# A change to a kernel

A Trainium2 kernel in Tile for eight cores. Each change is traced through the code before it is run; then its result is given, and at the end why.

## The inputs

From the reference program:

~~~python
D_MODEL = 2048
BATCH = 1
SEQ = 256
DEPTH = 1
D_CONV = 512
N_CONV_GROUPS = 4
D_ATT = 1024
N_HEADS = 8
HEAD_DIM = 128
D_CFM = 512
N_CFM_GROUPS = 4
D_MIX = D_CONV + D_ATT + D_CFM
D_IN = 3 * D_CONV + 3 * D_ATT + 2 * D_CFM
SHORT_CONV_W = 3
CFM_CONV_W = 31
MOBA_BLOCK = 256
MOBA_TOPK = 3
Q_CHUNK = 64
N_GROUPS = 4
EXPERTS_PER_GROUP = 8
N_EXPERTS = N_GROUPS * EXPERTS_PER_GROUP
TOPK_IN_GROUP = 2
D_EXPERT = 512
ROW_BLOCK = 128
EPS = 1e-6
NEG = -1e30
kernel_name = 'hymba_parallel_conv_moba_conformer_hmoe'
_drawn_inputs = setup_float32
def setup_float32(seed: int = 0) -> dict:
    key = jax.random.key(0)
    ks = jax.random.split(key, 20)
    L, D = DEPTH, D_MODEL
    def nrm(k, shape, scale):
        return jax.random.normal(k, shape, jnp.float32) * scale
    return {
        'x': nrm(ks[0], (BATCH, SEQ, D), 1.0),
        'norm1_g': 1.0 + nrm(ks[1], (L, D), 0.01),
        'w_in': nrm(ks[2], (L, D, D_IN), D ** -0.5),
        'conv_a_w': nrm(ks[3], (L, SHORT_CONV_W, D_CONV), SHORT_CONV_W ** -0.5),
        'conv_c_w': nrm(ks[4], (L, CFM_CONV_W, D_CFM), CFM_CONV_W ** -0.5),
        'conv_c_b': nrm(ks[5], (L, D_CFM), 0.01),
        'ln_c_g': 1.0 + nrm(ks[6], (L, D_CFM), 0.01),
        'ln_c_b': nrm(ks[7], (L, D_CFM), 0.01),
        'w_out': nrm(ks[8], (L, D_MIX, D), D_MIX ** -0.5),
        'norm2_g': 1.0 + nrm(ks[9], (L, D), 0.01),
        'router_g_w': nrm(ks[10], (L, D, N_GROUPS), D ** -0.5),
        'router_g_b': nrm(ks[11], (L, N_GROUPS), 0.01),
        'router_e_w': nrm(ks[12], (L, D, N_EXPERTS), D ** -0.5),
        'router_e_b': nrm(ks[13], (L, N_EXPERTS), 0.01),
        'w_gate': nrm(ks[14], (L, N_EXPERTS, D, D_EXPERT), D ** -0.5),
        'w_up': nrm(ks[15], (L, N_EXPERTS, D, D_EXPERT), D ** -0.5),
        'w_down': nrm(ks[16], (L, N_EXPERTS, D_EXPERT, D), D_EXPERT ** -0.5),
        'final_g': 1.0 + nrm(ks[17], (D,), 0.01),
    }
def setup_float32(seed=0):
    import zlib
    import numpy as np
    out = dict(_drawn_inputs(seed))
    spreads = {}
    factors = {'norm1_g': 2.909,
     'conv_c_b': 3.441,
     'ln_c_g': 14.004,
     'ln_c_b': 49.054,
     'norm2_g': 3.218,
     'router_g_b': 8.883,
     'router_e_b': 19.693,
     'final_g': 180.779}
    for name, (base, spread) in spreads.items():
        noise = np.random.default_rng([zlib.crc32(name.encode()), seed]).standard_normal(out[name].shape)
        drawn = base * np.exp(spread * noise) if base else spread * noise
        out[name] = __import__('jax').numpy.asarray(drawn.astype(out[name].dtype))
    for name, factor in factors.items():
        out[name] = (out[name] * factor).astype(out[name].dtype)
    return out
def setup_inputs():
    return {k: jnp.asarray(v).astype(jnp.bfloat16) for k, v in setup_float32(0).items()}
~~~

## The kernel

This version passes the check below. Parts that the changes do not touch are left out, as marked.

~~~python
import ml_dtypes
import numpy as np
import concourse.bass as bass
from concourse import mybir
from concourse.libnrt import PhysicalAddress, get_dma_mask_from_physical, logical_to_physical_core_id
BF = mybir.dt.bfloat16
F16 = mybir.dt.float16
F32 = mybir.dt.float32
ALU = mybir.AluOpType
ACTF = mybir.ActivationFunctionType
AX = mybir.AxisListType
AXES = ("core_a", "core_b", "hbm")
EPS = 1e-6
C = 64
C0 = 64
NE = 4
NB = 3
def input_shard_spec():
    return {
        "conv_a_w": (None, None, AXES),
        "conv_c_w": (None, None, AXES),
        "conv_c_b": (None, AXES),
        "ln_c_g": (None, AXES),
        "ln_c_b": (None, AXES),
        "w_out": (None, None, AXES),
        "router_g_w": (None, AXES, None),
        "router_e_w": (None, AXES, None),
        "w_gate": (None, AXES, None, None),
        "w_up": (None, AXES, None, None),
        "w_down": (None, AXES, None, None),
    }
def _core_of_rank(arm, rank):
    phys = logical_to_physical_core_id(arm.logical - arm.logical % 8 + rank, arm.node_id_4)
    return PhysicalAddress.from_phys(phys), get_dma_mask_from_physical(arm.pa.phys, phys)
def _consts(nc):
    p = np.arange(128)
    ident = (p[:, None] == p[None, :]).astype(np.float32)
# ... lines 38 to 47 left out
    own = np.zeros((8, 128, 2, 32), np.float32)
# ... lines 49 to 52 left out
    own = own.reshape(8 * 128, 64).astype(ml_dtypes.bfloat16)
    slope = np.zeros((8, 128, 1), np.float32)
    for r in range(8):
        slope[r] = 2.0 ** (-(r + 1))
# ... lines 57 to 60 left out
        nc.inline_tensor(own, name="ktab_own"),
        nc.inline_tensor(slope.reshape(1024, 1), name="ktab_slope"),
    )
def kernel(tc, ins, outs):
    nc = tc.nc
    out = outs[0][0]
    tab_i, tab_b, tab_f, tab_own, tab_slope = _consts(nc)
    sy, act, dve, pool_e, pe = nc.sync, nc.scalar, nc.vector, nc.gpsimd, nc.tensor
    stream = []
    def load(out_ap, in_ap, depth=5):
        i = sy.dma_start(out=out_ap, in_=in_ap)
        if len(stream) >= depth:
            tc.add_manual_dep(
                i.ins,
                stream[-depth].ins.name,
                mybir.DependencyInfo(mybir.DependencyClass.Sync, mybir.DependencyReason.DATA),
                reason="stream depth",
            )
        stream.append(i)
# ... lines 80 to 82 left out
    ):
        st_lg = cst.tile([128, 2, 37], F32, name="lg")
        xn_all = cst.tile([128, 2, 8, 256], BF, name="xn_all")
        identb = cst.tile([128, 128], BF, name="identb")
        tabb = cst.tile([128, 128 + 64 + 2 * C], BF, name="tabb")
        tabf = cst.tile([128, 256], F32, name="tabf")
        own = cst.tile([128, 2, 32], BF, name="own")
        slope = cst.tile([128, 1], F32, name="slope")
        gT2 = cst.tile([128, 16], F32, name="gT2")
        rbias = cst.tile([128, 36], BF, name="rbias")
        tri, sel, iota, iota_all = tabb[:, 0:128], tabb[:, 128:192], tabb[:, 192 : 192 + C], tabb[:, 192 + C : 192 + 2 * C]
        identf, grpf = tabf[:, 0:128], tabf[:, 128:256]
        gf = cst.tile([128, 512], BF, name="gf")
        onesb = cst.tile([128, 128], BF, name="onesb")
        onesf = cst.tile([128, 128], F32, name="onesf")
        act.dma_start(out=identb[:], in_=tab_i[:])
        x_sb = wp.tile([128, 2, 2048], BF, name="x_sb", tag="Xg0")
        xv = ins["x"][0].rearrange("(c p) d -> p c d", p=128)
        for q in range(4):
            load(x_sb[:, :, 512 * q : 512 * q + 512], xv[:, :, 512 * q : 512 * q + 512])
        pid_sp = sy.partition_id()
        pid_dve = dve.partition_id()
        pid_pool = pool_e.partition_id()
        epst = cst.tile([128, 1], F32, name="epst")
        act.preload_act_table_set("natural_log_exp_and_others")
        pool_e.memset(epst[:], EPS)
        pool_e.memset(onesb[:], 1.0)
        def rsqrt(dst, src, scale, part=slice(0, 128)):
            act.activation(dst, src, ACTF.Ln, bias=epst[part], scale=scale)
            act.activation(dst, dst, ACTF.Exp, scale=-0.5)
        pool_e.memset(onesf[:], 1.0)
        def load_expert(e, slot):
            gs = ins["w_gate"][0, e].rearrange("(p k) f -> p k f", p=128)
            us = ins["w_up"][0, e].rearrange("(p k) f -> p k f", p=128)
            ds_ = ins["w_down"][0, e].rearrange("(k p) f -> p k f", p=128)
            gt, dt_ = [], []
            for q in range(4):
                g = wp.tile([128, 4, 2, 512], BF, name="wgu", tag=f"{slot}g{q}")
                gt.append(g)
                for s in range(2):
                    k0 = 4 * q + 2 * s
                    load(g[:, 2 * s : 2 * s + 2, 0, :], gs[:, k0 : k0 + 2])
                    load(g[:, 2 * s : 2 * s + 2, 1, :], us[:, k0 : k0 + 2])
            for q in range(4):
                d = wp.tile([128, 4, 512], BF, name="wd", tag=f"{slot}d{q}")
                dt_.append(d)
                for s in range(2):
                    if e == 3 and q == 3:
                        load(d[:, :, 256 * s : 256 * s + 256], ds_[:, :, 512 * q + 256 * s : 512 * q + 256 * s + 256])
                    else:
                        load(d[:, 2 * s : 2 * s + 2], ds_[:, 2 * s : 2 * s + 2, 512 * q : 512 * q + 512])
            return gt, dt_
        with tc.sbuf_pool(name="pa", bufs=1) as pa, tc.psum_pool(name="psd", bufs=1) as pd, tc.psum_pool(name="psa", bufs=7) as psp:
            def bank():
                return psp.tile([128, 512], F32, name="bk", tag="bk")
            def bankb():
                return psp.tile([128, 1024], BF, name="bkb", tag="bk")
            ln_src = pa.tile([1, 512], F32, name="ln_src")
            ln_dst = pa.tile([8, 512], F32, name="ln_dst")
            ac_src = pa.tile([128, 2, 256], BF, name="ac_src")
            ac_dst = pa.tile([128, 8, 2, 256], BF, name="ac_dst")
            yb_src = pa.tile([128, 256], F16, name="yb_src")
            yb_dst = pa.tile([128, 8, 256], F16, name="yb_dst")
            st_src = pa.tile([128, 2, 37], F32, name="st_src")
            st_dst = pa.tile([128, 8, 2, 37], F32, name="st_dst")
            xn_src = pa.tile([128, 2, 256], BF, name="xn_src")
            cc_ctx = tc.collective(
                replica_groups=[list(range(8))],
                shared_outs=[ln_dst[:], ac_dst[:], yb_dst[:], st_dst[:], xn_all[:]],
                sems=6,
            )
            cc = cc_ctx.__enter__()
            s_ln, s_ya, s_yb, s_st, s_xn, s_yc = cc.sems
            gv = pa.tile([16, 128], BF, name="gv")
            act.dma_start(out=gv[:], in_=ins["norm1_g"][0].rearrange("(k p) -> k p", p=128))
            win = ins["w_in"][0].rearrange("(k p) c -> p k c", p=128)
            w12 = wp.tile([128, 16, 256], BF, name="w12", tag="Xg3")
            wq = wp.tile([128, 16, 128], BF, name="wq", tag="Xd0")
            wk = wp.tile([128, 16, 128], BF, name="wk", tag="Xd1")
            wv = wp.tile([128, 16, 128], BF, name="wv", tag="Xd2")
            wb = wp.tile([128, 16, 64], BF, name="wb", tag="Xd3")
            for dst, off, wid in (
                (w12[:, :, 0:64], 512, 64),
                (w12[:, :, 64:128], 4608, 64),
                (w12[:, :, 128:192], 1024, 64),
                (w12[:, :, 192:256], 5120, 64),
                (wq[:], 1536, 128),
                (wk[:], 2560, 128),
                (wv[:], 3584, 128),
                (wb[:], 0, 64),
            ):
                if off == 1536:
                    sy.dma_start(out=tabf[:], in_=tab_f[:])
                    sy.dma_start(out=slope[:], in_=tab_slope[bass.ds(pid_sp * 128, 128), :])
                if off == 3584:
                    sy.dma_start(out=tabb[:], in_=tab_b[:])
                    sy.dma_start(out=own[:], in_=tab_own[bass.ds(pid_sp * 128, 128), :].rearrange("p (c m) -> p c m", c=2))
                    for j in range(4):
                        sy.dma_start(out=gf[32 * j : 32 * j + 32], in_=ins["final_g"][512 * j : 512 * j + 512].rearrange("(o f) -> o f", o=1).to_broadcast([32, 512]))
                for h in range(2):
                    load(dst[:, 8 * h : 8 * h + 8], win[:, 8 * h : 8 * h + 8, bass.ds(pid_sp * wid + off, wid)])
            cw = pa.tile([31, 128], BF, name="cw")
# ... lines 185 to 187 left out
            cvec = pa.tile([128, 3], BF, name="cvec")
# ... lines 189 to 191 left out
            rw = pa.tile([128, 2, 36], BF, name="rw")
# ... lines 193 to 196 left out
            g2l = pa.tile([128, 18], BF, name="g2l")
# ... lines 198 to 200 left out
            )
            pool_e.dma_start(out=g2l[:, 2:18], in_=ins["norm2_g"][0].rearrange("(p k) -> p k", p=128))
            gT = pa.tile([128, 16], F32, name="gT")
            cwT = pa.tile([128, 31], F32, name="cwT")
            cvf = pa.tile([128, 5], F32, name="cvf")
            R = pa.tile([128, 256], F32, name="R")
            hi = wp.tile([128, 16, 256], BF, name="hi", tag="Xg1")
            lo = wp.tile([128, 16, 256], BF, name="lo", tag="Xg2")
            scr = wp.tile([128, 2048], BF, name="scr", tag="Bd3")
            scr2 = wp.tile([128, 2048], BF, name="scr2", tag="Bd2")
            bias = pa.tile([128, 2, 256], F32, name="bias")
            g2f = pa.tile([128, 2], F32, name="g2f")
            rwg = pa.tile([128, 2, 36], F32, name="rwg")
            xl = pa.tile([128, 2, 256], BF, name="xl")
            xl_flat = xl[:].rearrange("p a b -> p (a b)")
            wac = pa.tile([128, 8, 256], BF, name="wac")
            wyb = pa.tile([128, 8, 256], BF, name="wyb")
# ... lines 218 to 223 left out
            def fpa(name, w=256):
                return pa.tile([128, w], F32, name=name)
            ms = tc.manual_schedule(engines={mybir.EngineType.PE, mybir.EngineType.Activation, mybir.EngineType.DVE, mybir.EngineType.Pool})
            ms.__enter__()
            cbuf = wp.tile([128, 4, 256], F32, name="cbuf", tag="Bd1")
            zbuf = wp.tile([128, 1024], F32, name="zbuf", tag="Bd0")
            zp, dr = zbuf[:, 0:286], zbuf[:, 512:768]
            pT = pa.tile([128, 2, 256], F32, name="pT")
# ... lines 232 to 244 left out
            dps = pd.tile([128, 512], F32, name="dps")
            def warm(n):
                for _ in range(n):
                    pe.matmul(dps[:, 0:128], onesb[:], onesb[:], start=True, stop=True)
            def warm512(n):
                for _ in range(n):
                    pe.matmul(dps[:], onesb[:], xl_flat, start=True, stop=True)
            warm(20)
            gps = bankb()
            pe.transpose(gps[:, 0:16], gv[:], identb[0:16, 0:16])
            dve.tensor_copy(gT[:], gps[:, 0:16])
            p1 = bank()
            def xpose(k):
                xt = bankb()
                for c in range(2):
                    pe.transpose(xt[:, c * 128 : c * 128 + 128], x_sb[:, c, 128 * k : 128 * k + 128], identb[:])
                act.activation(hi[:, k], xt[:, 0:256], ACTF.Copy, scale=gT[:, k : k + 1])
                dve.scalar_tensor_tensor(lo[:, k], xt[:, 0:256], gT[:, k : k + 1], hi[:, k], ALU.mult, ALU.subtract)
            def pstep(ps, w, k, mcols=128):
                pe.matmul(ps[0:mcols, 0:256], w[:, k], hi[:, k], start=(k == 0), stop=False)
                pe.matmul(ps[0:mcols, 0:256], w[:, k], lo[:, k], start=False, stop=(k == 15))
            LAG = 12
            for k in range(16 + LAG):
                if k < 16:
                    xpose(k)
                if k >= LAG:
                    pstep(p1, w12[:, :, 0:128], k - LAG)
            ss = pa.tile([128, 2], F32, name="ss")
            rstd = pa.tile([128, 2], F32, name="rstd")
            rstdq = pa.tile([128, 2], F32, name="rstdq")
            act.activation(scr[:], x_sb[:, 0], ACTF.Square, accum_out=ss[:, 0:1])
            dve.scalar_tensor_tensor(scr2[:], x_sb[:, 1], 1.0, x_sb[:, 1], ALU.mult, ALU.mult, accum_out=ss[:, 1:2])
            rsqrt(rstd[:], ss[:], 1.0 / 2048)
            for c in range(2):
                dve.tensor_scalar(dr[:, 128 * c : 128 * c + 128], identf, rstd[:, c : c + 1], None, ALU.mult)
            dve.tensor_scalar(rstdq[:], rstd[:], 128.0**-0.5, None, ALU.mult)
            dve.tensor_copy(xl[:], x_sb[:, :, bass.ds(pid_dve * 256, 256)])
            p2 = bank()
            for k in range(12):
                pstep(p2, w12[:, :, 128:256], k)
            rps = bank()
            pe.matmul(rps[:, 0:256], onesf[:], dr, start=True, stop=True)
            act.copy(R[:], rps[:, 0:256])
            for k in range(12, 16):
                pstep(p2, w12[:, :, 128:256], k)
            cps = bankb()
            pe.transpose(cps[:, 0:31], cw[:], identb[0:31, 0:31])
            act.copy(cwT[:], cps[:, 0:31])
            t1, t2 = fpa("t1"), fpa("t2")
            dve.tensor_tensor(t1[:], p1[:, 0:256], R[:], ALU.mult)
            dve.tensor_tensor(t2[:], p2[:, 0:256], R[:], ALU.mult)
            hp = slice(64, 128)
            act.preload_act_table_set("sigmoid_and_others")
            act.activation(t2[hp], t2[hp], ACTF.Sigmoid)
            act.preload_act_table_set("natural_log_exp_and_others")
            dve.tensor_tensor(zp[:, 30:286], t1[:], t2[:], ALU.mult)
            pq = bank()
            for k in range(16):
                pstep(pq, wq, k)
            pk = bank()
            for k in range(16):
                pstep(pk, wk, k)
            qT, kT = fpa("qT"), fpa("kT")
            v = pa.tile([128, 2, 128], F32, name="v")
            sc = [bank(), bank()]
            def value(c):
                pv = bank()
                for k in range(16):
                    pe.matmul(pv[:, 0:128], hi[:, k, 128 * c : 128 * c + 128], wv[:, k], start=(k == 0), stop=False)
                    pe.matmul(pv[:, 0:128], lo[:, k, 128 * c : 128 * c + 128], wv[:, k], start=False, stop=(k == 15))
                return pv
            zz = fpa("zz", 512)
            cv = zz[:, 0:256]
            cv2, cv3 = cbuf[:, 0], cbuf[:, 1]
            sm = pa.tile([128, 2, 256], F32, name="sm")
            mx = pa.tile([128, 2, 3], F32, name="mx")
            ND = 21
            act.activation(cv3, zp[:, 0:256], ACTF.Copy, scale=cwT[:, 0:1])
            for j in range(1, 31 - ND):
                pr = cbuf[:, 2 + j % 2]
                act.activation(pr, zp[:, j : j + 256], ACTF.Copy, scale=cwT[:, j : j + 1])
                pool_e.tensor_tensor(cv3, cv3, pr, ALU.add)
                if j == 3:
                    act.copy(qT[:], pq[:, 0:256])
            dve.tensor_scalar(cv, zp[:, 30:286], cwT[:, 30:31], cvf[:, 0:1], ALU.mult, ALU.add)
            dve.tensor_scalar(cv2, zp[:, 29:285], cwT[:, 29:30], None, ALU.mult)
            for i, j in enumerate(range(28, 30 - ND, -1)):
                o = cv2 if i % 2 else cv
                dve.scalar_tensor_tensor(o, zp[:, j : j + 256], cwT[:, j : j + 1], o, ALU.mult, ALU.add)
                if i == 12:
                    dve.tensor_tensor(kT[:], pk[:, 0:256], R[:], ALU.mult)
            dve.tensor_tensor(cv, cv, cv2, ALU.add)
            dve.tensor_tensor(cv, cv, cv3, ALU.add)
            act.activation(zz[hp, 256:512], cv[hp], ACTF.Square)
            eB = load_expert(1, "B")
            pv = [value(0)]
            for c in range(2):
                wdt = 128 * (c + 1)
                pe.matmul(sc[c][:, 0:wdt], qT[:, 128 * c : 128 * c + 128], kT[:, 0:wdt], start=True, stop=True)
            pv.append(value(1))
            lps = bank()
            pe.matmul(lps[0:1, :], onesf[hp, 0:1], zz[hp, :], start=True, stop=True)
            act.copy(ln_src[:], lps[0:1, :])
            n = cc.remote_dma_broadcast_einops(ln_dst[:], ln_src[:], remote_sem=s_ln, repeat="R p f -> S (R p) f")
            cc.wait_inc(s_ln, n, acquire=[ln_dst[:]])
            for c in range(2):
                wdt = 128 * (c + 1)
                s = sm[:, c, 0:wdt]
                dve.scalar_tensor_tensor(s, sc[c][:, 0:wdt], rstdq[:, c : c + 1], bias[:, c, 0:wdt], ALU.mult, ALU.add)
                dve.tensor_reduce(mx[:, c, 0:1], s, AX.X, ALU.max, negate=True)
                act.activation(s, s, ACTF.Exp, bias=mx[:, c, 0:1], accum_out=mx[:, c, 1:2])
            for c in range(2):
                act.activation(v[:, c], pv[c][:, 0:128], ACTF.Copy, scale=rstd[:, c : c + 1])
# ... lines 358 to 362 left out
            p3 = bank()
            def bstep(k):
                pe.matmul(p3[0:64, 0:256], wb[:, k], hi[:, k], start=(k == 0), stop=(k == 15))
                pe.matmul(p3[64:128, 0:256], wb[:, k], lo[:, k], start=(k == 0), stop=(k == 15))
            for k in range(14):
                bstep(k)
            for c in range(2):
                for b in range(c + 1):
                    tp = bank()
                    pe.transpose(tp[:, 0:128], sm[:, c, 128 * b : 128 * b + 128], identf)
                    act.copy(pT[:, b, 128 * c : 128 * c + 128], tp[:, 0:128])
            for k in range(14, 16):
                bstep(k)
            xps = [bank(), bank()]
            for m in range(2):
                for c in range(2):
# ... lines 379 to 387 left out
            var, zc = lw[hp, 0:256], lw[hp, 256:512]
            mean = zz[hp, 256:512]
            act.copy(bg[lo64], p3[hp, 0:256])
            act.activation(mean, lsum[hp, 0:256], ACTF.Copy, scale=1.0 / 512)
            act.copy(yb_src[:], yps[:, 0:256])
            n = cc.remote_dma_broadcast_einops(yb_dst[:], yb_src[:], remote_sem=s_yb, repeat="R p f -> S p R f")
            cc.wait_inc(s_yb, n, acquire=[yb_dst[:]])
            dve.tensor_tensor(var, mean, mean, ALU.mult)
            dve.scalar_tensor_tensor(var, lsum[hp, 256:512], 1.0 / 512, var, ALU.mult, ALU.subtract)
# ... lines 397 to 400 left out
            dve.tensor_tensor(bg[lo64], bg[lo64], p3[lo64, 0:256], ALU.add)
# ... lines 402 to 409 left out
            n = cc.remote_dma_broadcast_einops(ac_dst[hp], ac_src[hp], remote_sem=s_yc, repeat="R p c f -> S p R c f")
            cc.wait_inc(s_yc, n, acquire=[ac_dst[hp]])
            dve.tensor_tensor(ac_src[lo64, 1], yac[lo64], ac_src[lo64, 0], ALU.subtract)
            n = cc.remote_dma_broadcast_einops(ac_dst[lo64], ac_src[lo64], remote_sem=s_ya, repeat="R p c f -> S p R c f")
            cc.wait_inc(s_ya, n, acquire=[ac_dst[lo64]])
            xnT = pa.tile([128, 2, 256], F32, name="xnT")
            for m in range(2):
# ... lines 417 to 438 left out
            n = cc.remote_dma_broadcast_einops(st_dst[:], st_src[:], remote_sem=s_st, repeat="R p c f -> S p R c f")
            cc.wait_inc(s_st, n, acquire=[st_dst[:]])
            n = cc.remote_dma_broadcast_einops(xn_all[:], xn_src[:], remote_sem=s_xn, repeat="R p c f -> S p c R f")
            cc.wait_inc(s_xn, n, acquire=[xn_all[:]])
            warm512(28)
            dve.tensor_reduce(st_lg[:], st_dst[:].rearrange("p r c f -> p c f r"), AX.X, ALU.add)
# ... lines 445 to 450 left out
        ):
            def bank():
                return psp.tile([128, 512], F32, name="bk", tag="bk")
            def bankb():
                return psp.tile([128, 1024], BF, name="bkb", tag="bk")
# ... lines 456 to 459 left out
            rstd2 = cst.tile([128, 2], F32, name="rstd2")
# ... lines 461 to 463 left out
            gm = cst.tile([128, 2, 1], F32, name="gm")
            dve.tensor_reduce(gm[:], lg[:, :, 0:4], AX.X, ALU.max)
            eg = cst.tile([128, 2, 4], F32, name="eg")
            dve.tensor_tensor(eg[:], lg[:, :, 0:4], gm[:].to_broadcast([128, 2, 4]), ALU.subtract)
            pen = cst.tile([128, 2, 4], F32, name="pen")
            dve.tensor_scalar(pen[:], eg[:], 0.0, -1e30, ALU.is_lt, ALU.mult)
            act.activation(eg[:], eg[:], ACTF.Exp)
            le = cst.tile([128, 2, 32], F32, name="le")
            mx8 = cst.tile([128, 2, 8], F32, name="mx8")
# ... lines 473 to 480 left out
            lel = cst.tile([128, 2, NE], F32, name="lel")
            dve.tensor_copy(lel[:], le[:, :, bass.ds(pid_dve * NE, NE)])
            m1 = cst.tile([128, 2, NE], F32, name="m1")
            m2 = cst.tile([128, 2, NE], F32, name="m2")
            A = cst.tile([128, 2, NE], F32, name="A")
            Ab = cst.tile([128, 2, NE], BF, name="Ab")
            G = cst.tile([128, 2, NE], F32, name="G")
# ... lines 488 to 497 left out
            pos = cst.tile([128, 2, NE], F32, name="pos")
# ... lines 499 to 501 left out
            P = pb.tile([128, 2, NE, C], BF, name="P")
            GPd = pb.tile([128, 2, NE, 2, C], BF, name="GPd")
# ... lines 504 to 506 left out
            pg = cst.tile([128, 2, 1], F32, name="pg")
            dve.tensor_reduce(pg[:], eg[:], AX.X, ALU.add)
            e2 = cst.tile([128, 2, 1], F32, name="e2")
            dve.tensor_tensor(e2[:], mx8[:, :, 1:2], mx8[:, :, 0:1], ALU.subtract)
            act.activation(e2[:], e2[:], ACTF.Exp)
            gg = cst.tile([128, 2, 2], F32, name="gg")
# ... lines 513 to 520 left out
            cmax = cst.tile([128, 1], F32, name="cmax")
            cint = cst.tile([128, 1], mybir.dt.int32, name="cint")
            pos_x = cst.tile([128, 2, NB, NE], F32, name="pos_x")
            g_x = cst.tile([128, 2, NB, NE], F32, name="g_x")
# ... lines 525 to 529 left out
            h2T = pb.tile([128, 16, NE, C], BF, name="h2T")
# ... lines 531 to 543 left out
            gpt = pb.tile([128, NE, 256], BF, name="gpt")
# ... lines 545 to 549 left out
            y_sb = pb.tile([128, NE, 4, 256], BF, name="y_sb")
            def activate(gu):
                sg = pb.tile([128, 256], F32, name="sg")
                sl = act.activation(sg[:], gu[:, 0:256], ACTF.Silu)
                hb = pb.tile([128, 256], BF, name="hb")
                dve.tensor_tensor(hb[:], sg[:], gu[:, 256:512], ALU.mult)
                ht = bankb()
                for fi in range(2):
                    pe.transpose(ht[:, 128 * fi : 128 * fi + 128], hb[:, 128 * fi : 128 * fi + 128], identb[:])
                hT = pb.tile([128, 2, 2, C], BF, name="hT")
                dve.tensor_copy(hT[:].rearrange("p a b s -> p (a b s)"), ht[:, 0:256])
                return hT, sl
            def gu_step(gu, lhs, rhs, k):
                for h in range(2):
                    pe.matmul(gu[64 * h : 64 * h + 64, :], lhs, rhs[:, :, 256 * h : 256 * h + 256], start=(k == 0), stop=(k == 15))
            def gate_up_mm(e, gu=None, ks=range(16)):
                wgt, _ = experts[e]
                gu = gu or bank()
                for k in ks:
                    gu_step(gu, h2T[:, k, e], wgt[k // 4][:, k % 4], k)
                return gu
            def down(w, hT, dst, i):
                yp = bank()
                for f in range(4):
                    h, fi = f // 2, f % 2
                    for dh in range(2):
                        pe.matmul(yp[64 * dh : 64 * dh + 64, 0:256], hT[:, fi, h], w[:, f, 256 * dh : 256 * dh + 256], start=(f == 0), stop=(f == 3))
                if i % 2:
                    act.copy(dst, yp[:, 0:256])
                else:
                    dve.tensor_copy(dst, yp[:, 0:256])
            def downs(e, hT):
                for q in range(4):
                    down(experts[e][1][q], hT, y_sb[:, e, q], q)
            fin2 = psf.tile([128, 512], F32, name="fin2")
            def warm(n):
                for _ in range(n):
                    pe.matmul(fin2[0:64, 0:256], onesb[:, 0:64], tabb[:, 0:256], start=True, stop=True, skip_group_check=True)
# ... lines 588 to 591 left out
            extra = wp.tile([128, 2, 2048], BF, name="extra", tag="Bg3")
            pool_e.memset(extra[:], 0.0)
            load_max = nc.values_load(cint[0:1, 0:1], min_val=0, max_val=256, skip_runtime_bounds_check_because="a count of 256 tokens")
            with tc.If(load_max > C0, preferred_fallthrough_block=False):
                with tc.For_i(0, NB, 1) as b, tc.For_i(0, NE, 1) as e:
                    i = b * NE + e
                    sel_x = pb.tile([128, 2, 2], F32, name="sel_x")
                    dve.tensor_copy(sel_x[:, :, 0:1], pos_x[:].rearrange("p c b e -> p c (b e)")[:, :, bass.ds(i, 1)])
                    dve.tensor_copy(sel_x[:, :, 1:2], g_x[:].rearrange("p c b e -> p c (b e)")[:, :, bass.ds(i, 1)])
                    px = pb.tile([128, 2, C], BF, name="px")
                    gx = pb.tile([128, 2, 2, C], BF, name="gx")
# ... lines 603 to 607 left out
                    gxt = pb.tile([128, 256], BF, name="gxt")
# ... lines 609 to 612 left out
                    hx = pb.tile([128, 16, C], BF, name="hx")
# ... lines 614 to 622 left out
                    for k2 in range(8):
                        wx = wp.tile([128, 2, 2, 512], BF, name="wx", tag=f"Bd{k2 % 2}")
# ... lines 625 to 629 left out
                    yx = pb.tile([128, 4, 256], BF, name="yx")
                    for q in range(4):
                        dx = wp.tile([128, 4, 512], BF, name="dx", tag=f"Bd{2 + q % 2}")
# ... lines 633 to 649 left out
            rs_dst = wp.tile([128, 4, 2, 512], BF, name="rs_dst", tag="Bg0")
            rs_src = wp.tile([128, 4, 2, 512], BF, name="rs_src", tag="Bg1")
            fall = wp.tile([128, 8, 512], BF, name="fall", tag="Bg2")
            fo = pb.tile([128, 512], BF, name="fo")
            pool_e.memset(fall[:], 0.0)
            def scatter(banks, es, q, off, w, first):
                for i, e in enumerate(es):
                    for c in range(2):
# ... lines 658 to 671 left out
            ) as cc:
                fin = psf.tile([128, 512], F32, name="fin")
# ... lines 674 to 687 left out
                f1 = pb.tile([128, 1], F32, name="f1")
                f2 = pb.tile([128, 1], F32, name="f2")
                def preacc(q):
                    acc = [bank(), bank()]
                    scatter(acc, range(3), q, 0, 256, (True, True))
                    for dh in range(2):
                        o = extra[:, :, 512 * q + 256 * dh : 512 * q + 256 * dh + 256]
                        dve.tensor_tensor(o, acc[dh][:].rearrange("p (c f) -> p c f", c=2), o, ALU.add)
# ... lines 696 to 702 left out
                fs = pb.tile([128, 512], BF, name="fs")
                fs2 = pb.tile([128, 256], BF, name="fs2")
                fg = pb.tile([128, 512], F32, name="fg")
                pieces = [(q, 0, 512) for q in range(3)] + [(3, 0, 256), (3, 256, 256)]
                def start3(i):
                    q, off, wid = pieces[i]
                    w = wid // 2
                    col = 512 * q + off
                    acc = [bank(), bank()]
                    pe.matmul(acc[0][:, 0 : 2 * w], identb[:], extra[:, :, col : col + w], start=True, stop=True, skip_group_check=True)
                    return acc
                def down3(i, acc):
                    q, off, wid = pieces[i]
                    w = wid // 2
                    wd = experts[3][1][q]
                    yp = bank()
                    for f in range(4):
                        h, fi = f // 2, f % 2
                        for dh in range(2):
                            pe.matmul(
                                yp[64 * dh : 64 * dh + 64, 0:w], hT[:, fi, h], wd[:, f, off + w * dh : off + w * dh + w], start=(f == 0), stop=(f == 3)
                            )
                    dve.tensor_copy(y_sb[:, 3, q, off // 2 : off // 2 + w], yp[:, 0:w])
                def view(t, i):
                    q, off, wid = pieces[i]
                    return t[:, q].rearrange("p c f -> p (c f)")[:, 2 * off : 2 * off + 2 * wid].rearrange("p (c f) -> p c f", c=2)
                def fold(i):
                    j, off, wid = pieces[i]
                    js = slice(32 * j, 32 * j + 32)
# ... lines 732 to 745 left out
                tc.add_manual_dep(
# ... lines 747 to 749 left out
                for i, (q, off, wid) in enumerate(pieces):
# ... lines 751 to 763 left out
                    )
                    cc.wait_inc(cc.sems[i], n, acquire=[dst])
                for i in range(4):
                    fold(i)
# ... lines 768 to 777 left out
                r3 = pb.tile([128, 1], F32, name="r3")
# ... lines 779 to 781 left out
                for arm in tc.SwitchCoreId([mybir.EngineType.Pool]):
# ... lines 783 to 785 left out
                    if rank == 0:
                        total = sum(_core_of_rank(arm, r)[1].bit_count() for r in range(8))
                        cc.wait_inc(cc.sems[5], total, acquire=[fall[:]])
                ov = out.rearrange("(c r a) (j f) -> j c a r f", c=2, r=8, j=4)
                for j in range(4):
# ... lines 791 to 795 left out
~~~

## The check

Each version is built for the chip and then run in the instruction-level simulator with its race detector on. The run must end, and the outputs must be finite and agree with the reference within bounds. A version can fail by a data race, a semaphore race, a deadlock, NaN or inf, wrong values, a read of memory that it has not written, or a refusal by the build. The simulator fills memory that was never written with NaN and refuses most reads of bytes that still belong to an earlier tile. Tile gives a tile its slot at its first write; tiles of one tag take their slots in the order in which the code first writes them, while other ready work may be reordered; a deadlock over slots is found when the kernel is built.

## Change 1, to the kernel above

~~~diff
--- before.py
+++ after.py
@@ -17,6 +17,8 @@
 NB = 3
 def input_shard_spec():
     return {
+        "norm1_g": (None, "hbm"),
+        "w_in": (None, "hbm", None),
         "conv_a_w": (None, None, AXES),
         "conv_c_w": (None, None, AXES),
         "conv_c_b": (None, AXES),
@@ -95,12 +97,18 @@
         gf = cst.tile([128, 512], BF, name="gf")
         onesb = cst.tile([128, 128], BF, name="onesb")
         onesf = cst.tile([128, 128], F32, name="onesf")
+        pid_sp = sy.partition_id()
+        par_sp = pid_sp % 2
         act.dma_start(out=identb[:], in_=tab_i[:])
-        x_sb = wp.tile([128, 2, 2048], BF, name="x_sb", tag="Xg0")
+        act.dma_start(out=tabf[:], in_=tab_f[:])
+        x_sb = wp.tile([128, 2, 1024], BF, name="x_sb", tag="Xg0")
         xv = ins["x"][0].rearrange("(c p) d -> p c d", p=128)
-        for q in range(4):
-            load(x_sb[:, :, 512 * q : 512 * q + 512], xv[:, :, 512 * q : 512 * q + 512])
-        pid_sp = sy.partition_id()
+        for q in range(2):
+            load(x_sb[:, :, 512 * q : 512 * q + 512], xv[:, :, bass.ds(par_sp * 1024 + 512 * q, 512)])
+        pid_pe = pe.partition_id()
+        par_pe = pid_pe % 2
+        pid_act = act.partition_id()
+        par_act = pid_act % 2
         pid_dve = dve.partition_id()
         pid_pool = pool_e.partition_id()
         epst = cst.tile([128, 1], F32, name="epst")
@@ -143,44 +151,54 @@
             ac_dst = pa.tile([128, 8, 2, 256], BF, name="ac_dst")
             yb_src = pa.tile([128, 256], F16, name="yb_src")
             yb_dst = pa.tile([128, 8, 256], F16, name="yb_dst")
+            pd_ = wp.tile([128, 8, 256], F32, name="pair_dst", tag="Xg2")
+            ps_ = wp.tile([128, 4, 256], F32, name="pair_src", tag="Bd3")
+            pair_dst = [pd_[:, i] for i in range(6)]
+            pair_src = [ps_[:, i] for i in range(4)] + [pd_[:, i] for i in (6, 7)]
+            ss = pa.tile([128, 2], F32, name="ss")
+            ssr = pa.tile([128, 2], F32, name="ssr")
             st_src = pa.tile([128, 2, 37], F32, name="st_src")
             st_dst = pa.tile([128, 8, 2, 37], F32, name="st_dst")
             xn_src = pa.tile([128, 2, 256], BF, name="xn_src")
             cc_ctx = tc.collective(
                 replica_groups=[list(range(8))],
-                shared_outs=[ln_dst[:], ac_dst[:], yb_dst[:], st_dst[:], xn_all[:]],
-                sems=6,
+                shared_outs=[ln_dst[:], ac_dst[:], yb_dst[:], st_dst[:], xn_all[:], ssr[:], pd_[:]],
+                sems=13,
             )
             cc = cc_ctx.__enter__()
-            s_ln, s_ya, s_yb, s_st, s_xn, s_yc = cc.sems
-            gv = pa.tile([16, 128], BF, name="gv")
+            s_ln, s_ya, s_yb, s_st, s_xn, s_yc = cc.sems[:6]
+            def pair_send(dst, src, sem):
+                for arm in tc.SwitchCoreId([mybir.EngineType.Pool], n=128):
+                    peer = PhysicalAddress.from_phys(arm.pa.phys ^ 1)
+                    mask = get_dma_mask_from_physical(arm.pa.phys, arm.pa.phys ^ 1)
+                    cc.remote_dma(dst, src, remote_sem=sem, pid=peer.pnc, routing_id=peer.rid, dma_engine_mask=mask)
+                cc.wait_inc(sem, 16, acquire=[dst])
+            gv = pa.tile([8, 128], BF, name="gv")
             act.dma_start(out=gv[:], in_=ins["norm1_g"][0].rearrange("(k p) -> k p", p=128))
             win = ins["w_in"][0].rearrange("(k p) c -> p k c", p=128)
-            w12 = wp.tile([128, 16, 256], BF, name="w12", tag="Xg3")
-            wq = wp.tile([128, 16, 128], BF, name="wq", tag="Xd0")
-            wk = wp.tile([128, 16, 128], BF, name="wk", tag="Xd1")
-            wv = wp.tile([128, 16, 128], BF, name="wv", tag="Xd2")
-            wb = wp.tile([128, 16, 64], BF, name="wb", tag="Xd3")
-            for dst, off, wid in (
-                (w12[:, :, 0:64], 512, 64),
-                (w12[:, :, 64:128], 4608, 64),
-                (w12[:, :, 128:192], 1024, 64),
-                (w12[:, :, 192:256], 5120, 64),
-                (wq[:], 1536, 128),
-                (wk[:], 2560, 128),
-                (wv[:], 3584, 128),
-                (wb[:], 0, 64),
+            w12 = wp.tile([128, 8, 512], BF, name="w12", tag="Xg3")
+            wq = wp.tile([128, 8, 256], BF, name="wq", tag="Xd0")
+            wk = wp.tile([128, 8, 256], BF, name="wk", tag="Xd1")
+            wv = wp.tile([128, 8, 256], BF, name="wv", tag="Xd2")
+            wb = wp.tile([128, 8, 128], BF, name="wb", tag="Xd3")
+            xl = pa.tile([128, 2, 256], BF, name="xl")
+            xl_flat = xl[:].rearrange("p a b -> p (a b)")
+            mine, peer = pid_sp * 64, (pid_sp // 2) * 128 + (1 - par_sp) * 64
+            for i, (col, off) in enumerate(
+                ((peer, 512), (peer, 4608), (peer, 1024), (peer, 5120), (mine, 512), (mine, 4608), (mine, 1024), (mine, 5120))
             ):
-                if off == 1536:
-                    sy.dma_start(out=tabf[:], in_=tab_f[:])
-                    sy.dma_start(out=slope[:], in_=tab_slope[bass.ds(pid_sp * 128, 128), :])
-                if off == 3584:
-                    sy.dma_start(out=tabb[:], in_=tab_b[:])
-                    sy.dma_start(out=own[:], in_=tab_own[bass.ds(pid_sp * 128, 128), :].rearrange("p (c m) -> p c m", c=2))
-                    for j in range(4):
-                        sy.dma_start(out=gf[32 * j : 32 * j + 32], in_=ins["final_g"][512 * j : 512 * j + 512].rearrange("(o f) -> o f", o=1).to_broadcast([32, 512]))
+                load(w12[:, :, 64 * i : 64 * i + 64], win[:, :, bass.ds(col + off, 64)])
+            sy.dma_start(out=slope[:], in_=tab_slope[bass.ds(pid_sp * 128, 128), :])
+            for w_, off in ((wq, 1536), (wk, 2560), (wv, 3584)):
                 for h in range(2):
-                    load(dst[:, 8 * h : 8 * h + 8], win[:, 8 * h : 8 * h + 8, bass.ds(pid_sp * wid + off, wid)])
+                    load(w_[:, 4 * h : 4 * h + 4], win[:, 4 * h : 4 * h + 4, bass.ds((pid_sp // 2) * 256 + off, 256)])
+            for i, col in enumerate((mine, peer)):
+                load(wb[:, :, 64 * i : 64 * i + 64], win[:, :, bass.ds(col, 64)])
+            load(xl[:], xv[:, :, bass.ds(pid_sp * 256, 256)])
+            sy.dma_start(out=tabb[:], in_=tab_b[:])
+            sy.dma_start(out=own[:], in_=tab_own[bass.ds(pid_sp * 128, 128), :].rearrange("p (c m) -> p c m", c=2))
+            for j in range(4):
+                sy.dma_start(out=gf[32 * j : 32 * j + 32], in_=ins["final_g"][512 * j : 512 * j + 512].rearrange("(o f) -> o f", o=1).to_broadcast([32, 512]))
             cw = pa.tile([31, 128], BF, name="cw")
             dve.memset(cw[:], 0.0)
             pool_e.dma_start(out=cw[28:31, 0:64], in_=ins["conv_a_w"][0])
@@ -200,19 +218,16 @@
                 in_=ins["norm2_g"][0, bass.ds(pid_pool * 256, 256)].rearrange("(m p) -> p m", p=128),
             )
             pool_e.dma_start(out=g2l[:, 2:18], in_=ins["norm2_g"][0].rearrange("(p k) -> p k", p=128))
-            gT = pa.tile([128, 16], F32, name="gT")
+            gT = pa.tile([128, 8], F32, name="gT")
             cwT = pa.tile([128, 31], F32, name="cwT")
             cvf = pa.tile([128, 5], F32, name="cvf")
             R = pa.tile([128, 256], F32, name="R")
-            hi = wp.tile([128, 16, 256], BF, name="hi", tag="Xg1")
-            lo = wp.tile([128, 16, 256], BF, name="lo", tag="Xg2")
-            scr = wp.tile([128, 2048], BF, name="scr", tag="Bd3")
-            scr2 = wp.tile([128, 2048], BF, name="scr2", tag="Bd2")
+            hl = wp.tile([128, 2, 8, 256], BF, name="hl", tag="Xg1")
+            hi, lo = hl[:, 0], hl[:, 1]
+            scrs = wp.tile([128, 2, 1024], BF, name="scr", tag="Bd2")
             bias = pa.tile([128, 2, 256], F32, name="bias")
             g2f = pa.tile([128, 2], F32, name="g2f")
             rwg = pa.tile([128, 2, 36], F32, name="rwg")
-            xl = pa.tile([128, 2, 256], BF, name="xl")
-            xl_flat = xl[:].rearrange("p a b -> p (a b)")
             wac = pa.tile([128, 8, 256], BF, name="wac")
             wyb = pa.tile([128, 8, 256], BF, name="wyb")
             wo = ins["w_out"][0]
@@ -249,70 +264,90 @@
             def warm512(n):
                 for _ in range(n):
                     pe.matmul(dps[:], onesb[:], xl_flat, start=True, stop=True)
-            warm(20)
+            warm(16)
             gps = bankb()
-            pe.transpose(gps[:, 0:16], gv[:], identb[0:16, 0:16])
-            dve.tensor_copy(gT[:], gps[:, 0:16])
+            pe.transpose(gps[:, 0:8], gv[:], identb[0:8, 0:8])
+            dve.tensor_copy(gT[:], gps[:, 0:8])
             p1 = bank()
+            p2 = bank()
             def xpose(k):
                 xt = bankb()
                 for c in range(2):
                     pe.transpose(xt[:, c * 128 : c * 128 + 128], x_sb[:, c, 128 * k : 128 * k + 128], identb[:])
                 act.activation(hi[:, k], xt[:, 0:256], ACTF.Copy, scale=gT[:, k : k + 1])
                 dve.scalar_tensor_tensor(lo[:, k], xt[:, 0:256], gT[:, k : k + 1], hi[:, k], ALU.mult, ALU.subtract)
-            def pstep(ps, w, k, mcols=128):
-                pe.matmul(ps[0:mcols, 0:256], w[:, k], hi[:, k], start=(k == 0), stop=False)
-                pe.matmul(ps[0:mcols, 0:256], w[:, k], lo[:, k], start=False, stop=(k == 15))
-            LAG = 12
-            for k in range(16 + LAG):
-                if k < 16:
+            def pstep(out_, lhs, k):
+                pe.matmul(out_, lhs, hi[:, k], start=(k == 0), stop=False)
+                pe.matmul(out_, lhs, lo[:, k], start=False, stop=(k == 7))
+            def proj(out_, w):
+                for k in range(8):
+                    pstep(out_, w[:, k], k)
+            def pair_add(ps, i, w=256):
+                pe.matmul(ps, identf, pair_dst[i][:, 0:w], start=False, stop=True, skip_group_check=True)
+            LAG = 5
+            for k in range(8 + LAG):
+                if k < 8:
                     xpose(k)
                 if k >= LAG:
-                    pstep(p1, w12[:, :, 0:128], k - LAG)
-            ss = pa.tile([128, 2], F32, name="ss")
+                    pstep(p1[:, 256:512], w12[:, k - LAG, 0:128], k - LAG)
+            own_, oth = slice(0, 256), slice(256, 512)
             rstd = pa.tile([128, 2], F32, name="rstd")
             rstdq = pa.tile([128, 2], F32, name="rstdq")
-            act.activation(scr[:], x_sb[:, 0], ACTF.Square, accum_out=ss[:, 0:1])
-            dve.scalar_tensor_tensor(scr2[:], x_sb[:, 1], 1.0, x_sb[:, 1], ALU.mult, ALU.mult, accum_out=ss[:, 1:2])
-            rsqrt(rstd[:], ss[:], 1.0 / 2048)
+            act.activation(scrs[:, 0], x_sb[:, 0], ACTF.Square, accum_out=ss[:, 0:1])
+            dve.scalar_tensor_tensor(scrs[:, 1], x_sb[:, 1], 1.0, x_sb[:, 1], ALU.mult, ALU.mult, accum_out=ss[:, 1:2])
+            pair_send(ssr[:], ss[:], cc.sems[6])
+            act.copy(pair_src[0], p1[:, oth])
+            pair_send(pair_dst[0], pair_src[0], cc.sems[7])
+            proj(p2[:, oth], w12[:, :, 128:256])
+            act.copy(pair_src[1], p2[:, oth])
+            pair_send(pair_dst[1], pair_src[1], cc.sems[8])
+            proj(p1[:, own_], w12[:, :, 256:384])
+            dve.tensor_tensor(rstd[:], ss[:], ssr[:], ALU.add)
+            rsqrt(rstd[:], rstd[:], 1.0 / 2048)
             for c in range(2):
                 dve.tensor_scalar(dr[:, 128 * c : 128 * c + 128], identf, rstd[:, c : c + 1], None, ALU.mult)
             dve.tensor_scalar(rstdq[:], rstd[:], 128.0**-0.5, None, ALU.mult)
-            dve.tensor_copy(xl[:], x_sb[:, :, bass.ds(pid_dve * 256, 256)])
-            p2 = bank()
-            for k in range(12):
-                pstep(p2, w12[:, :, 128:256], k)
             rps = bank()
             pe.matmul(rps[:, 0:256], onesf[:], dr, start=True, stop=True)
             act.copy(R[:], rps[:, 0:256])
-            for k in range(12, 16):
-                pstep(p2, w12[:, :, 128:256], k)
+            proj(p2[:, own_], w12[:, :, 384:512])
             cps = bankb()
             pe.transpose(cps[:, 0:31], cw[:], identb[0:31, 0:31])
             act.copy(cwT[:], cps[:, 0:31])
             t1, t2 = fpa("t1"), fpa("t2")
-            dve.tensor_tensor(t1[:], p1[:, 0:256], R[:], ALU.mult)
-            dve.tensor_tensor(t2[:], p2[:, 0:256], R[:], ALU.mult)
+            dve.tensor_tensor(t1[:], p1[:, own_], pair_dst[0], ALU.add)
+            dve.tensor_tensor(t1[:], t1[:], R[:], ALU.mult)
+            dve.tensor_tensor(t2[:], p2[:, own_], pair_dst[1], ALU.add)
+            dve.tensor_tensor(t2[:], t2[:], R[:], ALU.mult)
             hp = slice(64, 128)
             act.preload_act_table_set("sigmoid_and_others")
             act.activation(t2[hp], t2[hp], ACTF.Sigmoid)
             act.preload_act_table_set("natural_log_exp_and_others")
             dve.tensor_tensor(zp[:, 30:286], t1[:], t2[:], ALU.mult)
+            def dyn(w, other):
+                sel_ = (1 - par_pe if other else par_pe) * 128
+                return [w[:, k, bass.ds(sel_, 128)] for k in range(8)]
+            def proj_dyn(out_, w, other):
+                for k, lhs in enumerate(dyn(w, other)):
+                    pstep(out_, lhs, k)
             pq = bank()
-            for k in range(16):
-                pstep(pq, wq, k)
+            proj_dyn(pq[:, oth], wq, True)
+            proj_dyn(pq[:, own_], wq, False)
             pk = bank()
-            for k in range(16):
-                pstep(pk, wk, k)
+            proj_dyn(pk[:, oth], wk, True)
+            pair_add(pq[:, own_], 2)
+            proj_dyn(pk[:, own_], wk, False)
             qT, kT = fpa("qT"), fpa("kT")
             v = pa.tile([128, 2, 128], F32, name="v")
-            sc = [bank(), bank()]
             def value(c):
                 pv = bank()
-                for k in range(16):
-                    pe.matmul(pv[:, 0:128], hi[:, k, 128 * c : 128 * c + 128], wv[:, k], start=(k == 0), stop=False)
-                    pe.matmul(pv[:, 0:128], lo[:, k, 128 * c : 128 * c + 128], wv[:, k], start=False, stop=(k == 15))
+                for k in range(8):
+                    pe.matmul(pv[:, 0:256], hi[:, k, 128 * c : 128 * c + 128], wv[:, k], start=(k == 0), stop=False)
+                    pe.matmul(pv[:, 0:256], lo[:, k, 128 * c : 128 * c + 128], wv[:, k], start=False, stop=(k == 7))
                 return pv
+            pv = [value(0)]
+            pair_add(pk[:, own_], 3)
+            pv.append(value(1))
             zz = fpa("zz", 512)
             cv = zz[:, 0:256]
             cv2, cv3 = cbuf[:, 0], cbuf[:, 1]
@@ -324,24 +359,41 @@
                 pr = cbuf[:, 2 + j % 2]
                 act.activation(pr, zp[:, j : j + 256], ACTF.Copy, scale=cwT[:, j : j + 1])
                 pool_e.tensor_tensor(cv3, cv3, pr, ALU.add)
-                if j == 3:
-                    act.copy(qT[:], pq[:, 0:256])
+                if j == 1:
+                    act.copy(pair_src[2], pq[:, oth])
+                    pair_send(pair_dst[2], pair_src[2], cc.sems[9])
+                if j == 6:
+                    act.copy(pair_src[3], pk[:, oth])
+                    pair_send(pair_dst[3], pair_src[3], cc.sems[10])
+                    act.copy(qT[:], pq[:, own_])
             dve.tensor_scalar(cv, zp[:, 30:286], cwT[:, 30:31], cvf[:, 0:1], ALU.mult, ALU.add)
             dve.tensor_scalar(cv2, zp[:, 29:285], cwT[:, 29:30], None, ALU.mult)
             for i, j in enumerate(range(28, 30 - ND, -1)):
                 o = cv2 if i % 2 else cv
                 dve.scalar_tensor_tensor(o, zp[:, j : j + 256], cwT[:, j : j + 1], o, ALU.mult, ALU.add)
-                if i == 12:
-                    dve.tensor_tensor(kT[:], pk[:, 0:256], R[:], ALU.mult)
+                if i == 18:
+                    dve.tensor_tensor(kT[:], pk[:, own_], R[:], ALU.mult)
             dve.tensor_tensor(cv, cv, cv2, ALU.add)
             dve.tensor_tensor(cv, cv, cv3, ALU.add)
             act.activation(zz[hp, 256:512], cv[hp], ACTF.Square)
             eB = load_expert(1, "B")
-            pv = [value(0)]
+            p3 = bank()
+            for k in range(8):
+                for x_, st in ((hi, 0), (lo, 7)):
+                    for h in range(2):
+                        pe.matmul(
+                            p3[64 * h : 64 * h + 64, 0:256], wb[:, k, 64 * h : 64 * h + 64], x_[:, k], start=(k == 0 and st == 0), stop=(k == 7 and st == 7)
+                        )
+            sc = [bank(), bank()]
             for c in range(2):
                 wdt = 128 * (c + 1)
                 pe.matmul(sc[c][:, 0:wdt], qT[:, 128 * c : 128 * c + 128], kT[:, 0:wdt], start=True, stop=True)
-            pv.append(value(1))
+            vs = pair_src[4].rearrange("p (c f) -> p c f", c=2)
+            for c in range(2):
+                act.activation(vs[:, c], pv[c][:, bass.ds((1 - par_act) * 128, 128)], ACTF.Copy, scale=rstd[:, c : c + 1])
+            pair_send(pair_dst[4], pair_src[4], cc.sems[11])
+            act.copy(pair_src[5][0:64], p3[64:128, 0:256])
+            pair_send(pair_dst[5][0:64], pair_src[5][0:64], cc.sems[12])
             lps = bank()
             pe.matmul(lps[0:1, :], onesf[hp, 0:1], zz[hp, :], start=True, stop=True)
             act.copy(ln_src[:], lps[0:1, :])
@@ -353,26 +405,20 @@
                 dve.scalar_tensor_tensor(s, sc[c][:, 0:wdt], rstdq[:, c : c + 1], bias[:, c, 0:wdt], ALU.mult, ALU.add)
                 dve.tensor_reduce(mx[:, c, 0:1], s, AX.X, ALU.max, negate=True)
                 act.activation(s, s, ACTF.Exp, bias=mx[:, c, 0:1], accum_out=mx[:, c, 1:2])
-            for c in range(2):
-                act.activation(v[:, c], pv[c][:, 0:128], ACTF.Copy, scale=rstd[:, c : c + 1])
+            vr = pair_dst[4].rearrange("p (c f) -> p c f", c=2)
+            for c in range(2):
+                act.activation(v[:, c], pv[c][:, bass.ds(par_act * 128, 128)], ACTF.Copy, scale=rstd[:, c : c + 1])
+                pool_e.tensor_tensor(v[:, c], v[:, c], vr[:, c], ALU.add)
             for c in range(2):
                 wdt = 128 * (c + 1)
                 s = sm[:, c, 0:wdt]
                 dve.reciprocal(mx[:, c, 2:3], mx[:, c, 1:2])
                 dve.tensor_scalar(s, s, mx[:, c, 2:3], None, ALU.mult)
-            p3 = bank()
-            def bstep(k):
-                pe.matmul(p3[0:64, 0:256], wb[:, k], hi[:, k], start=(k == 0), stop=(k == 15))
-                pe.matmul(p3[64:128, 0:256], wb[:, k], lo[:, k], start=(k == 0), stop=(k == 15))
-            for k in range(14):
-                bstep(k)
             for c in range(2):
                 for b in range(c + 1):
                     tp = bank()
                     pe.transpose(tp[:, 0:128], sm[:, c, 128 * b : 128 * b + 128], identf)
                     act.copy(pT[:, b, 128 * c : 128 * c + 128], tp[:, 0:128])
-            for k in range(14, 16):
-                bstep(k)
             xps = [bank(), bank()]
             for m in range(2):
                 for c in range(2):
@@ -387,7 +433,6 @@
             lw = fpa("lw", 512)
             var, zc = lw[hp, 0:256], lw[hp, 256:512]
             mean = zz[hp, 256:512]
-            act.copy(bg[lo64], p3[hp, 0:256])
             act.activation(mean, lsum[hp, 0:256], ACTF.Copy, scale=1.0 / 512)
             act.copy(yb_src[:], yps[:, 0:256])
             n = cc.remote_dma_broadcast_einops(yb_dst[:], yb_src[:], remote_sem=s_yb, repeat="R p f -> S p R f")
@@ -398,7 +443,7 @@
             dve.tensor_tensor(zc, cv[hp], mean, ALU.subtract)
             rsqrt(var, var, 1.0, hp)
             dve.tensor_tensor(zc, zc, var, ALU.mult)
-            dve.tensor_tensor(bg[lo64], bg[lo64], p3[lo64, 0:256], ALU.add)
+            dve.tensor_tensor(bg[lo64], p3[lo64, 0:256], pair_dst[5][lo64], ALU.add)
             dve.tensor_tensor(bg[lo64], bg[lo64], R[lo64], ALU.mult)
             dve.tensor_tensor(yac[lo64], bg[lo64], cv[lo64], ALU.mult)
             act.preload_act_table_set("silu_and_others")
~~~

### Trace

1. Hunks in order.
 - `input_shard_spec`: `norm1_g` and `w_in` are split over "hbm".
 - Inputs: `x_sb` shrinks to [128, 2, 1024]; `par_sp`, `par_pe` and `par_act` appear; the `tabf` load moves to the ACT queue.
 - Exchange: `pd_` (tag Xg2) and `ps_` (tag Bd3), `ss` and `ssr`, 13 semaphores, and `pair_send`.
 - Weights: `w12`, `wq`, `wk`, `wv` and `wb` have 8 k-steps and doubled columns; `xl` is loaded by DMA.
 - `hi` and `lo` share `hl` (Xg1); the scratch tiles become `scrs` (Bd2).
 - Projections run over 8 k-steps into column halves `own_` and `oth`; `pair_add` adds received partials in PSUM; sends 0 to 5 are placed in the code.
 - Tail: `p3` moves up, `v` is summed on Pool, and `bg` takes `pair_dst[5]`.

2. Sharding. AXES ends in "hbm", so the last axis is taken as rank parity. Core 5 has `par_sp` = 1, reads x columns 1024 to 2047, and holds the second 1024 rows of `w_in` and of `norm1_g`. `gv` is [8, 128], transposed with `identb[0:8, 0:8]` to 8 columns. These agree, and peer `phys ^ 1` fits the pairing on the printed lines, though the mapping of logical to physical cores is not printed.

3. Columns. For core 5, `mine` = 320 and `peer` = 2*128 + 0 = 256. For core 4, `mine` = 256 and `peer` = 320. The first four loads of `w12` are the peer's, so lhs 0:128 and 128:256 give what is sent; 256:384 and 384:512 give the core's own. For `wq`, base (5 // 2)*256 = 512 and own half 128 gives 640 = 5*128, as before.

4. Slots. `pd_` is 8*256*4 = 8192 bytes, as is an expert's g tile of 4*2*512*2. `ps_` is 4*256*4 = 4096, as a d tile. `w12` and `hl` are 8192 each, and `scrs` is 4096. No tag grows. `load_expert(1, "B")` rewrites Bd3 after sends 0 to 3 were coded, the last readers of `ps_`, so its release does not depend on later code.

5. Two groups in one bank: does the second `start` damage the first? p1 `oth` finishes at k = 7; then p1 `own_` starts with first_mm. The Trainium skill's PSUM page states that first_mm clears bits over the bank, not data, so the finished `oth` data survives. After `own_` ends its own columns' bits are set, so a later `start=False` into them adds. Bank sharing between ACT's copy and PE is a same-bank pair that Tile orders.

6. `p3`: at k = 0 `hi` starts partitions 0:64 and 64:128, which are distinct quadrants; `lo` follows with start False, and k = 7 with `lo` stops. Eight k-steps over hi and lo are all covered. `act.copy(pair_src[5][0:64], p3[64:128, ...])` moves a PSUM half to the lower partitions, 64 lanes to 64 lanes.

7. PSUM count at `sc`: live are pv0, pv1, p3, sc0, sc1, which is five of seven. `lps` needs a sixth. `act.copy(qT[:], pq[:, own_])` at j = 6 is coded before and is the last use of pq, so its bank returns without waiting on `lps`. No cycle here.

8. Sends 0 and 1. Write: `act.copy(pair_src[0], p1[:, oth])`. Then `pair_send(pair_dst[0], pair_src[0], cc.sems[7])` ends in `cc.wait_inc(sem, 16, acquire=[dst])`. Reader: `dve.tensor_tensor(t1[:], p1[:, own_], pair_dst[0], ALU.add)`, coded afterwards, so the acquire precedes it. `pair_dst[1]` on semaphore 8 is the same, and `ssr` is acquired before `rstd` adds it. Each has its own semaphore.

9. Send 2. Who has filled `pair_dst[2]` when `pair_add(pq[:, own_], 2)` reads it? The code order is:
 - `proj_dyn(pq[:, oth], wq, True)` and `proj_dyn(pq[:, own_], wq, False)`
 - `proj_dyn(pk[:, oth], wk, True)`
 - `pair_add(pq[:, own_], 2)`, whose matmul has `pair_dst[2]` as moving operand
 - pk own, value(0), `pair_add(pk[:, own_], 3)`, value(1)
 - the convolution loop, where at `j == 1` stands `act.copy(pair_src[2], pq[:, oth])` followed by `pair_send(pair_dst[2], pair_src[2], cc.sems[9])`.
 The acquire of `pair_dst[2]` is coded after the matmul that needs it.

10. Could dependency tracking still order the matmul behind the arrival? Tile builds RAW and WAR from accesses in traced order. At the `pair_add` the only acquires of `pd_` were slices 0 and 1; slice 2 has no earlier local writer. The later acquire becomes a write after this read, the opposite direction. The manual schedule names PE, and nothing printed moves a PE matmul behind a Pool wait traced later.

11. Could the peer's data be there by luck? On core 4 the copy into `pair_src[2]` reads the pq bank, which `pair_add` writes and which is coded earlier, so bank tracking puts core 4's copy, and hence its send, after core 4's own `pair_add`. Core 5 is alike. The core that reaches its `pair_add` first therefore reads before its peer has sent slice 2. On that core, at least, slice 2 (bytes 2048 to 3071 of Xg2 per partition) is unwritten: `pd_` is now the first tile of that tag, since `lo` left it, and no memset of it is printed.

12. Slice 3 repeats this: `pair_add(pk[:, own_], 3)` comes before the send at `j == 6`. The unwritten contents are NaN. The peer's remote write of slice 2 is also unordered with the local read, so a race stands beside it, but its write comes after the read on the leading core.

13. Remaining places. `pair_src[4]` and `[5]` are `pd_[:, 6]` and `[:, 7]`, local writes inside a shared output; no peer targets these slices. `v` is summed on Pool from SBUF only, which is legal. The `xl` load precedes `warm512`. `pair_dst[4]` and `[5]` are read after their sends. Whether `SwitchCoreId(n=128)` fits inside the manual schedule the Trainium skill does not say.

14. Weighing. The certain fault is the pair of PE reads coded before the acquire of what they read. First met is the read of never-written bytes of `pair_dst[2]`; the unordered remote write follows. The forecast is a failure as a read of unwritten memory, with NaN or a reported race as the near alternatives.

Verdict before the run: it reads memory that it has not written, or goes out of bounds (chance of passing: 4 in 100).

### Result

The version read memory that it had not written, or went out of bounds.

~~~text
concourse.bass_interp.WorkerFailure: Worker process crashed during simulation: 1 (exit code 1), 2 (exit code 1), 3 (exit code 1), 4 (exit code 1), 5 (exit code 1), 6 (exit code 1), 7 (exit code 1), 8 (exit code 1)
Worker 1 raised RuntimeError: Attempt to read data for sbuf tensor pair_dst_147 (id: 26) accessed memory that's uninitialized
(The other workers' errors are in this exception's `raised`, and on stderr.)
~~~

## Trying a fix

Steps 9 and 12 found it: the message's `pair_dst_147` is `pd_`, and PE reads slices 2 and 3 ahead of sends on `cc.sems[9]` and `cc.sems[10]`. Both acquires must precede their `pair_add`; moving the sends up leaves `qT`'s copy in place. Only worker 1's error is printed.

~~~diff
--- before.py
+++ after.py
@@ -334,8 +334,12 @@
             proj_dyn(pq[:, oth], wq, True)
             proj_dyn(pq[:, own_], wq, False)
+            act.copy(pair_src[2], pq[:, oth])
+            pair_send(pair_dst[2], pair_src[2], cc.sems[9])
             pk = bank()
             proj_dyn(pk[:, oth], wk, True)
             pair_add(pq[:, own_], 2)
             proj_dyn(pk[:, own_], wk, False)
+            act.copy(pair_src[3], pk[:, oth])
+            pair_send(pair_dst[3], pair_src[3], cc.sems[10])
             qT, kT = fpa("qT"), fpa("kT")
             v = pa.tile([128, 2, 128], F32, name="v")
@@ -360,10 +364,5 @@
                 act.activation(pr, zp[:, j : j + 256], ACTF.Copy, scale=cwT[:, j : j + 1])
                 pool_e.tensor_tensor(cv3, cv3, pr, ALU.add)
-                if j == 1:
-                    act.copy(pair_src[2], pq[:, oth])
-                    pair_send(pair_dst[2], pair_src[2], cc.sems[9])
                 if j == 6:
-                    act.copy(pair_src[3], pk[:, oth])
-                    pair_send(pair_dst[3], pair_src[3], cc.sems[10])
                     act.copy(qT[:], pq[:, own_])
             dve.tensor_scalar(cv, zp[:, 30:286], cwT[:, 30:31], cvf[:, 0:1], ALU.mult, ALU.add)
~~~

Each `pair_add` now follows the acquire of its slice, so PE waits for the peer's data. Neither send depends on its own core's matching `pair_add`, because the copy out of the bank is coded first, so no cycle between two peers arises. Bank and SBUF totals stay the same. The remaining risk is a fault further on that the crash hid, in sends 4 and 5, in slot order, or in values. It is moderate. Chance of passing: 77 in 100.

The patched version passed the check.

The run confirms that sending and acquiring slices 2 and 3 before their adds clears the failure; the patched version was not run on a chip. The patch cures the fault and keeps the split and all the sends. It gives up the place of copies 2 and 3 among the convolution's ACT steps, which now follow both copies. Each `pair_add` could instead move behind its send in the loop. No run tested either hunk alone.

## Why change 1 failed

The rule comes from the tools' source: by default `cc.wait_inc` only declares a count, and later accesses of the buffers in `acquire=` wait for it. A matmul coded earlier waits for nothing. Before the change these projections needed no peer: each core summed all 16 k-steps itself. A chip would be harmed: nothing makes TensorE wait for the data, so on at least one core of a pair stale bytes would be added into q and k (not run).

The trace in hindsight. The forecast was right. Step 9 decided it by setting the early `pair_add` against the send at `j == 1`; step 11 closed the chance of lucky arrival through the pq bank. Step 10 has a false phrase: "a Pool wait traced later". By default `cc.wait_inc` executes nothing and holds no engine, so there is no Pool wait. The step's conclusion, that the matmul is not ordered behind the arrival, stands. Step 12's second early read, slice 3, is gone from the patched version, as is the unordered peer write to slice 2 that it named beside the read. Step 2 leaned on a core mapping that is not printed, and step 13 left `SwitchCoreId(n=128)` open; the patched version keeps that call inside the manual schedule and passes.

To carry over. When a change consumes data that a peer sends, check that every read that needs this data is coded after the `wait_inc` that acquires it. Check too that the core's own send does not wait for that read: with both peers alike, neither could then send.
